# A change to a kernel

A Trainium2 kernel in raw Bass. Each change is traced through the code before it is run; then its result is given, and at the end why.

## The inputs

From the reference program:

~~~python
D_MODEL = 1024
BATCH = 1
SEQ = 512
DEPTH = 2
PLE_DIM = 256
HEAD_DIM = 64
SB_WIDTH = D_MODEL // 4
SB_HEADS = SB_WIDTH // HEAD_DIM
MLA_WIDTH = D_MODEL // 2
MLA_HEADS = MLA_WIDTH // HEAD_DIM
MLA_NOPE_DIM = 64
MLA_ROPE_DIM = 32
MLA_V_DIM = HEAD_DIM
MLA_Q_RANK = 384
MLA_KV_RANK = 256
CONV_WIDTH = D_MODEL // 4
CONV_K = 3
MIX_WIDTH = SB_WIDTH + MLA_WIDTH + CONV_WIDTH
IN_SIZES = (SB_WIDTH, SB_WIDTH, SB_WIDTH,
            MLA_Q_RANK, MLA_KV_RANK, MLA_ROPE_DIM,
            CONV_WIDTH, CONV_WIDTH, CONV_WIDTH)
IN_WIDTH = sum(IN_SIZES)
D_FF = 2816
Q_BLOCK = 128
ROPE_BASE = 10000.0
EPS = 1e-6
NEG_INF = -1e30
N_HEADS_A = 12
N_KV_A = 4
IDX_HEADS = 8
IDX_DIM = 64
IDX_ROPE_DIM = 32
TOPK_MAX = 256
DIL_PATTERNS = ((128, 1), (512, 4), (2048, 16))
HEADS_PER_DIL = 4
N_MEM_HEADS = 4
MEM_TOKENS = 256
D_FF_2 = ((8 * D_MODEL // 3 + 255) // 256) * 256
BLK = 128
ROPE_THETA = 10000.0
NEG = -1e30
A_IN = sum(A_SIZES)
B_IN = sum(B_SIZES)
def setup_inputs(seed=0):
    out = dict(first_inputs(seed))
    for name, value in second_inputs(seed + 1).items():
        if name != "x":
            out[name + "_2"] = value
    return out
def setup_inputs(seed=0):
    import zlib
    import numpy as np
    out = dict(_drawn_inputs(seed))
    spreads = {}
    factors = {'g_mla_q': 6.565,
     'g_mla_kv': 4.512,
     'g_ple_pre': 3.488,
     'l0_norm_mix_2': 7.922,
     'l0_norm_mem_2': 8.0,
     'l0_norm_ffn_2': 7.766,
     'l1_norm_mix_2': 8.0,
     'l1_norm_mem_2': 22.373,
     'l1_norm_ffn_2': 21.551}
    for name, (base, spread) in spreads.items():
        noise = np.random.default_rng([zlib.crc32(name.encode()), seed]).standard_normal(out[name].shape)
        drawn = base * np.exp(spread * noise) if base else spread * noise
        out[name] = __import__('jax').numpy.asarray(drawn.astype(out[name].dtype))
    for name, factor in factors.items():
        out[name] = (out[name] * factor).astype(out[name].dtype)
    return out
~~~

## The kernel

This version passes the check below. Parts that the changes do not touch are left out, as marked.

~~~python
from contextlib import ExitStack, contextmanager
import numpy as np
import concourse.bass as bass
from concourse import mybir
P = 128
D, S, DEPTH = 1024, 512, 2
KD = D // P
QB = S // P
PLE = 256
HD = 64
FF = 2816
KF = FF // P
# ... lines 13 to 40 left out
C_ID, C_TRI, C_ONEN, C_PMLA, C_PFULL, C_PIDX = range(0, 6 * P, P)
NC_F = 6 * P
M_STRICT, M_BAND, M_CAUSAL, M_DIL16 = 0, P, 2 * P, 3 * P
NM = 4 * P
# ... lines 45 to 70 left out
    def now(self, s):
        return self._value(s) + self.credit.get(s.name, 0)
# ... lines 73 to 86 left out
def program(nc, A, trips):
    ctx = ExitStack()
    at = [-(-nc.sbuf_base // 32) * 32]
    def region(n):
        o = at[0]
        at[0] += n
        assert at[0] <= nc.sbuf_usable_end, at[0]
# ... lines 94 to 103 left out
    slot_at = [region(8 * KB) for _ in range(RING)]
# ... lines 105 to 115 left out
    cf = sb("cf", [P, NC_F])
    mb = sb("mb", [P, NM], BF16)
    identb = sb("identb", [P, P], BF16)
# ... lines 119 to 146 left out
    VMEM = {"dsa": sb("VMEMa", [P, MB, 4 * HD], offset=ar + 80 * KB), "dil": sb("VMEMb", [P, MB, 4 * HD], offset=ar + 48 * KB)}
# ... lines 148 to 154 left out
    OH = {"dsa": sb("OHa", [P, KD, S], F32R, offset=ar + 56 * KB), "dil": sb("OHb", [P, KD // 2, S], F32R, offset=ar + 56 * KB), "mla": HH}
    OL = {"dsa": sb("OLa", [P, KD, S], F32R, offset=ar + 16 * KB), "dil": sb("OLb", [P, KD // 2, S], F32R, offset=ar + 64 * KB), "mla": HL}
    for kind in ("dsa", "dil"):
# ... lines 158 to 165 left out
    PRT = {"mla": sb("PRTa", [P, 4 * S], offset=SQo)}
    PRT["dsa"] = PRT["dil"] = PRT["mem_dsa"] = PRT["mem_dil"] = sb("PRTb", [P, 8 * S], offset=HHo)
# ... lines 168 to 175 left out
    PA, PB, PC, PD = (ctx.enter_context(nc.psum_tensor(f"ps{x}", [P, 2, S], F32)) for x in "ABCD")
    MS_Y, MS_X = PD[:, 0], PD[:, 1]
    credit = {}
    def sem(name, start=0):
        credit[name] = start
        return ctx.enter_context(nc.semaphore(name))
# ... lines 182 to 201 left out
    yb_ready = sem("yb_ready")
# ... lines 203 to 225 left out
    ident, tri, onen = cf[:, C_ID:C_ID + P], cf[:, C_TRI:C_TRI + P], cf[:, C_ONEN:C_ONEN + P]
# ... lines 227 to 232 left out
    def mla_rows():
        for c in range(MH // 2):
            for b in range(QB):
                for half in range(2):
                    h, n, cols = 2 * c + half, (b + 1) * P, slice(b * P, (b + 1) * P)
                    r, t = slice(64 * half, 64 * half + 64), slice(32 * (h % 4), 32 * (h % 4) + 32)
                    yield h, None, [(QM[r, c, cols], PROJ[r, c, 0:n], None, 0, 0, n),
                                    (QM[t, 4 + h // 4, cols], PROJ[t, C_KR, 0:n], mb[:, M_CAUSAL:M_CAUSAL + P], b * P, 0, n)], \
                        [VTM[:, j, h * HD:(h + 1) * HD] for j in range(b + 1)], cols
    def dsa_rows():
        for c in range(6):
            for b in range(QB):
                for half in range(2):
                    r = slice(64 * half, 64 * half + 64)
                    kv = 2 * (c // 3) + half
                    n = (b + 1) * P
                    yield 2 * c + half, PROJ[r, c, b * P:(b + 1) * P], \
                        [(PROJ[r, 6 + c // 3, 0:n], SEL[b][:, :], 0, 0, n)], \
                        [VT[:, 0, j, kv * HD:(kv + 1) * HD] for j in range(b + 1)], slice(b * P, (b + 1) * P)
    DIL_PAIRS = [(c, b) for c in range(2) for b in range(QB)]
    dil_bank = lambda j, x: (PA, PB)[j % 2][:, x]
    dil_first = lambda b: 0 if b > 0 else P
    dil_stat = lambda c, b, x: (2 * c + x) * QB + b
    dil_part = lambda b, g: slice(dil_first(b), 2 * P) if g == 0 else slice(2 * P, S)
    def dil_probs(j, x):
        i = 2 * j + x
        return (PR, PR2)[i // 8][:, i % 8 * S:(i % 8 + 1) * S]
    def dil_turns(j):
        b = DIL_PAIRS[j][1]
        return [(x, k) for x in range(2) for k in range(0 if b > 0 else 1, 4)]
    def dil_values(c, b, x, k):
        hc = slice((2 * c + x) * HD, (2 * c + x + 1) * HD)
        return (VT[:, 0, b - 1 + k, hc], slice(b * P, (b + 1) * P)) if k < 2 else (VT[:, k - 1, b, hc], slice(b, S, QB))
    dil_turned_at = lambda j, i: (j % 4 * 8 + i) * P
    dil_turn_bank = lambda t: (PC, PA)[t % 4 // 2][:, t % 2]
    def mem_rows(first_q, values):
        for c in range(2):
            for b in range(QB):
                for h in (2 * c, 2 * c + 1):
                    r = slice(64 * (h % 2), 64 * (h % 2) + 64)
                    yield h, PROJ[r, first_q + h // 2, b * P:(b + 1) * P], \
                        [(KVM[r, h // 2, :], None, 0, 0, MEM)], \
                        [values[:, j, h * HD:(h + 1) * HD] for j in range(MB)], slice(b * P, (b + 1) * P)
    CHUNKS = {"dsa": [10, 11, 12, 13, 14, 15] + list(range(10)) + [16, 17], "dil": list(range(IN_DIL))}
    QUERIES = {"dsa": [0, 1, 2, 3, 4, 5, 16, 17], "dil": [0, 1, 6, 7, 12, 13, 18, 19]}
    INDEX, MEMORY_ROUNDS = 8, 10
    index_weight_bank = PB[:, 0]
    logit_bank = lambda i: (PB, PC)[i % 4 // 2][:, i % 2]
    MASKED = MS_X[:, 0:P]
    MEMORY_AT = (8, 9, 12, 13)
    LOGITS = [(b, h) for b in range(1, QB) for h in range(IDXH)]
    RAN = {"mla": lambda: list(mla_rows()), "dsa": lambda: list(dsa_rows()),
           "mem_dsa": lambda: list(mem_rows(16, VMEM["dsa"])), "mem_dil": lambda: list(mem_rows(18, VMEM["dil"]))}
# ... lines 286 to 291 stand in the diff
        if which == "mem_dil":
            return PRM[:, i % 8 * MEM:(i % 8 + 1) * MEM]
        return PR[:, i % 8 * S:(i % 8 + 1) * S]
    def turned_slots(which):
        return PRT[which].shape[-1] // (2 * S)
    def turned(which, pair, block):
        at = pair % turned_slots(which) * 2 * S + block * P
        return PRT[which][:, at:at + P]
    def pair_blocks(pair):
        return len(pair[0][3]) + len(pair[1][3])
    def row_width(row):
        return max(seg[-2] + seg[-1] for seg in row[2])
    def groups(blocks):
        return [(g, min(4, blocks - g)) for g in range(0, blocks, 4)]
    def pairs_of(which):
        rows = RAN[which]()
        return [rows[i:i + 2] for i in range(0, len(rows), 2)]
    def rope_list(which):
        if which == "key":
            return [(PROJ[:, C_KR], P, tabM, C_PMLA)]
        if which == "idx":
            return [(PROJ[:, c], P, tabI, C_PIDX) for c in (14, 10, 11, 12, 13)]
        if which == "dsa":
            return [(PROJ[:, c], P, tabF, C_PFULL) for c in range(8)]
        return [(PROJ[:, 6 * g + c], P, tabF, C_PFULL) for g in range(3) for c in range(4)]
    def v_list(which):
        if which == "sb":
            return [([PROJ[:, C_SV + c, b * P:(b + 1) * P] for b in range(QB)], VT[:, 0, :, c * P:(c + 1) * P]) for c in range(2)]
        if which == "mla":
            return [([PROJ[:, C_SV + c, b * P:(b + 1) * P] for b in range(QB)], VTM[:, :, c * P:(c + 1) * P]) for c in range(4)]
        if which == "dsa":
            return [([PROJ[:, 8 + c, b * P:(b + 1) * P] for b in range(QB)], VT[:, 0, :, c * P:(c + 1) * P]) for c in range(2)]
        if which in ("mem_dsa", "mem_dil"):
            return [([KVM[:, 2 + c, b * P:(b + 1) * P] for b in range(MB)], VMEM[which[4:]][:, :, c * P:(c + 1) * P]) for c in range(2)]
        out = [([PROJ[:, 4 + c, b * P:(b + 1) * P] for b in range(QB)], VT[:, 0, :, c * P:(c + 1) * P]) for c in range(2)]
        for g in (1, 2):
            out += [([PROJ[:, 6 * g + 4 + c, b::QB] for b in range(QB)], VT[:, g, :, c * P:(c + 1) * P]) for c in range(2)]
        return out
    em_bank = lambda m: (PA if m < 2 else PB)[:, m % 2]
    ple_bank = lambda g: (PC, PA, PB, PC)[g // 2][:, g % 2]
    gate_bank = lambda m: (PA[:, 0], PA[:, 1], PC[:, 0])[m % 3]
    up_bank = lambda m: (PB[:, 0], PB[:, 1], PC[:, 1])[m % 3]
    mix_bank = lambda p: (PB, PC)[p // 2][:, p % 2] if p < 4 else PA[:, p % 2]
    gate_square = lambda m: YSS[:] if m == 0 else SQ[:, 1] if m == KD - 1 else MS_X
    SB_PAIRS = [(c, b) for c in range(2) for b in reversed(range(QB))]
# ... lines 337 to 339 left out
    sb_bank = lambda i: (PB, PA)[i // 2 % 2][:, i % 2, 0:sb_w(SB_UNITS[i][1])]
# ... lines 341 to 345 left out
    def _(sp):
# ... lines 347 to 352 left out
        def ring(pieces, lag=RING):
            nonlocal turn
            for _ in range(pieces):
# ... lines 356 to 360 left out
        def border():
# ... lines 362 to 365 left out
        def ffn():
            border()
# ... lines 368 to 370 left out
        with n.loop(DEPTH):
            ffn()
            border()
# ... lines 374 to 377 left out
            border()
        border()
# ... lines 380 to 382 left out
        for k in range(KD):
            sp.wait_ge(yb_ready, DEPTH * KD + k + 1)
# ... lines 385 to 387 left out
    def _(pool):
# ... lines 389 to 398 left out
        def ring(pieces, tiles=TILES):
            nonlocal turn
            for _ in range(pieces):
# ... lines 402 to 406 left out
        def border():
# ... lines 408 to 416 left out
        def ffn():
            border()
# ... lines 419 to 424 left out
            down()
        with n.loop(DEPTH):
            ffn()
            border()
            rounds(12)
            rounds(MH, KQ + KKV)
            rounds(KD)
            ffn()
            ring(RING)
            split(RING, TILES)
            split(RING + 1, TILES)
            n.full(hl_ready, KD)
            ring(RING)
        border()
        rounds(12)
        pool.wait_ge(ch_ready, n.now(ch_ready) + DEPTH * (KQ + KKV) + KD)
        for half in (slice(0, 4), slice(4, 8)):
            pool.tensor_tensor(NL[:, half], NRAW[:, half], NH[:, half], ALU.subtract).then_inc(cl_ready, 4)
        rounds(4 + KD)
        plain_ffn()
        n.full(hl_ready, KD)
        rounds(IN_DIL + 4 + KD // 2)
        plain_ffn()
    @block.tensor
    def _(pe):
        n = Counts(pe, credit, trips)
        pe.sem_inc(piece_used, AHEAD)
        taken = 0
        def next_slot():
            nonlocal taken
            taken += 1
            return (taken - 1) % RING
        def piece(slot, out, hi, lo, tiles, start=True, stop=True, cols=(0, P), first_tile=0, done=piece_used):
            for t in range(tiles):
                w = slice((first_tile + t) * P + cols[0], (first_tile + t) * P + cols[1])
                pe.matmul(out, WH[slot][:, w], hi[:, t], start=start and t == 0, stop=False)
                pe.matmul(out, WL[slot][:, w], hi[:, t], start=False, stop=False)
                mm = pe.matmul(out, WH[slot][:, w], lo[:, t], start=False, stop=stop and t == tiles - 1)
            if done is not None:
                mm.then_inc(done, 1)
        def chunk_high(slot, out, k):
            w = slice(k * P, (k + 1) * P)
            pe.matmul(out, WH[slot][:, w], HH[:, k], start=k == 0, stop=False)
            pe.matmul(out, WL[slot][:, w], HH[:, k], start=False, stop=False)
        def chunk_low(slot, out, k):
# ... lines 470 to 477 stand in the diff
                for slot, out in four[2:]:
                    chunk_high(slot, out, k)
                    chunk_low(slot, out, k)
            pe.wait_ge(w_split, n.full(w_split, 2))
            for k in range(KD):
                pe.wait_ge(hh_ready, n.full(hh_ready))
                for slot, out in four[:2]:
                    chunk_high(slot, out, k)
                if k > 0:
                    second_pair(k - 1)
                pe.wait_ge(hl_ready, n.full(hl_ready))
                for slot, out in four[:2]:
                    chunk_low(slot, out, k)
            second_pair(KD - 1)
        def first_by_chunk(out):
            slot = next_slot()
            pe.wait_ge(w_split, n.full(w_split))
            for k in range(KD):
                pe.wait_ge(hh_ready, n.full(hh_ready))
                pe.wait_ge(hl_ready, n.full(hl_ready))
                chunk_high(slot, out, k)
                chunk_low(slot, out, k)
        def whole(out, slot=None):
            slot = next_slot() if slot is None else slot
            pe.wait_ge(w_split, n.full(w_split))
            piece(slot, out, HH, HL, KD)
        def whole_around_mean_square(out, slot):
            pe.wait_ge(w_split, n.full(w_split))
            piece(slot, out, HH, HL, KD // 2, stop=False, done=None)
            mean_square_x()
            piece(slot, out, HH[:, KD // 2:], HL[:, KD // 2:], KD // 2, start=False, first_tile=KD // 2)
        def mean_square_x():
            pe.wait_ge(xsum_ready, n.full(xsum_ready))
            pe.matmul(MS_X, onen, Y[:, 0], start=True, stop=True).then_inc(xms_ready, 1)
        def ffn(normed=True, embedding=False):
            if normed:
                first_four((gate_bank(0), up_bank(0), gate_bank(1), up_bank(1)))
                whole_around_mean_square(gate_bank(2), RING)
                whole(up_bank(2), RING + 1)
            else:
                first_by_chunk(gate_bank(0))
                whole(up_bank(0))
                mean_square_x()
                for m in (1, 2):
                    whole(gate_bank(m))
# ... lines 523 to 535 left out
            with n.loop(2):
                for m in range(4):
                    output_room(normed)
                    for q, tiles in enumerate(DOWN):
                        pe.wait_ge(hid_ready, hid + 8 * q + tiles)
                        pe.wait_ge(w_split, n.full(w_split))
                        piece(next_slot(), PC[:, m % 2], HIDH[:, 8 * q:], HIDL[:, 8 * q:], tiles, q == 0, q == 2)
            if normed and not embedding:
                mean_square_y()
        def embed_and_gates():
            held = (next_slot(), next_slot())
            made, taken_before = n.now(em_done), n.now(pj_done)
            n.full(em_done, KD)
            def embed(m):
                if m >= 4:
                    pe.wait_ge(em_done, made + m - 1)
                piece(held[m // 4], em_bank(m), PH, PL, 2, first_tile=2 * (m % 4), done=piece_used if m % 4 == 3 else part_done)
            def third_gate(k):
                if k == 0:
                    pe.wait_ge(w_split, n.full(w_split))
                    pe.wait_ge(em_done, made + 2)
                chunk_high(RING, ple_bank(2), k)
                chunk_low(RING, ple_bank(2), k)
            pe.wait_ge(yss_step, n.full(yss_step, KD - 2))
            pe.matmul(MS_Y, onen, YSS[:], start=True, stop=False)
            pe.wait_ge(p_ready, n.full(p_ready, 2))
            pe.wait_ge(w_split, n.full(w_split, 2))
            embed(0)
            pe.wait_ge(ysq_ready, n.full(ysq_ready, KD))
            pe.matmul(MS_Y, onen, SQ[:, 1], start=False, stop=True).then_inc(ms_ready, 1)
            for m in range(1, 4):
                embed(m)
            pair = [(next_slot(), ple_bank(g)) for g in range(2)]
            pe.wait_ge(w_split, n.full(w_split, 2))
            for k in range(KD):
                pe.wait_ge(hh_ready, n.full(hh_ready))
                for slot, out in pair:
                    chunk_high(slot, out, k)
                if k >= 4:
                    third_gate(2 * k - 8)
                pe.wait_ge(hl_ready, n.full(hl_ready))
                for slot, out in pair:
                    chunk_low(slot, out, k)
                if k < 4:
                    embed(4 + k)
                else:
                    third_gate(2 * k - 7)
            pe.wait_ge(em_done, n.now(em_done))
            whole(ple_bank(3), RING + 1)
            mean_square_x()
            for g in range(4, KD):
# ... lines 587 to 592 stand in the diff
            if normed:
                pe.wait_ge(out_free, n.room(out_free))
            else:
                pe.wait_ge(x_ready, n.full(x_ready) - 2)
        def mean_square_y():
            pe.wait_ge(yss_step, n.full(yss_step, KD - 2))
            pe.matmul(MS_Y, onen, YSS[:], start=True, stop=False)
            pe.wait_ge(ysq_ready, n.full(ysq_ready, KD))
            pe.matmul(MS_Y, onen, SQ[:, 1], start=False, stop=True).then_inc(ms_ready, 1)
        def squares(k, width=S, out=MS_X, some=None):
            for i in some or range(k):
                pe.wait_ge(sq_ready, n.full(sq_ready))
                pe.matmul(out[:, 0:width], onen, SQ[:, i % 2, 0:width],
                          start=i == 0, stop=i == k - 1).then_inc(sq_used, 1)
        def project_mix():
            first_four([mix_bank(p) for p in range(4)])
            whole_around_mean_square(mix_bank(4), RING)
            whole(mix_bank(5), RING + 1)
            n.room(pj_done, 6)
            for p in range(6, IN_A):
                pe.wait_ge(pj_done, n.room(pj_done))
                whole(PA[:, p % 2])
                if p == 7:
                    squares(KQ, out=MS_Y)
                if p == 8:
                    squares(KKV, out=MS_X)
                    rotate(rope_list("key"))
                if p == SB_V_AT:
                    pe.wait_ge(rot_done, n.now(rot_done))
                    to_tokens("sb")
        def to_tokens(which):
            if which != "sb":
                pe.wait_ge(pj_done, n.now(pj_done))
                pe.wait_ge(rot_done, n.now(rot_done))
                pe.wait_ge(pt_done, n.now(pt_done))
            for v, tokens in enumerate(v_list(which)):
                to_token(tokens, v)
        def to_token(tokens, v):
            pe.wait_ge(vt_done, n.room(vt_done))
            for b, s in enumerate(tokens[0]):
                t = pe.transpose(PC[:, v % 2, b * P:(b + 1) * P], s, ident)
            t.then_inc(vt_ready, 1)
        def stick_breaking_and_latent_heads():
            def z(u):
                c, b = SB_PAIRS[u]
# ... lines 638 to 646 left out
                for x in range(2):
                    pe.matmul(sb_bank(2 * u + x)[:, 0:P], identb[:], mb[:, M_STRICT:M_STRICT + P], start=False, stop=True).then_inc(z_ready, 1)
            def r(i):
                c, b, x = SB_UNITS[i]
                pe.wait_ge(zsp_ready, n.full(zsp_ready))
                for k in range(b, QB):
                    o = sb_bank(i)[:, (k - b) * P:]
                    at = slice(sb_at(k), sb_at(k) + sb_w(k))
                    mm = pe.matmul(o, tri if k == b else onen, SBL[:, x, at], start=False, stop=k == QB - 1, skip_group_check=True)
# ... lines 656 to 665 left out
            def latent_pieces(m):
# ... lines 667 to 675 left out
                if m % 2 == 1:
                    piece(slot, PC[:, 0], CH, CL, KQ, done=None)
                    piece(slot, PC[:, 1], CH[:, KQ:], CL[:, KQ:], KKV, first_tile=KQ)
                else:
                    turned_queries = m // 2 < 2
                    piece(slot, PC[:, 0], CH[:, KQ:], CL[:, KQ:], KKV, done=None if turned_queries else piece_used)
                    if turned_queries:
                        piece(slot, PC[:, 1], CH, CL, KQ, first_tile=KKV)
            def turn_latents(c):
# ... lines 685 to 688 left out
                if c < 2:
                    n.room(rot_done)
                    pe.matmul(PD[:, 1], cf[:, C_PMLA:C_PMLA + P], QM[:, 4 + c], start=True, stop=True).then_inc(rot_ready, 1)
                pe.wait_ge(vt_done, n.now(vt_done))
                n.room(vt_done)
                for b, src in enumerate(v_list("mla")[c][0]):
                    t = pe.transpose(latent_value_bank(c)[:, b * P:(b + 1) * P], src, ident)
# ... lines 696 to 718 left out
        def rotate(ropes, first=0):
            for v, (src, rows, tab, perm) in enumerate(ropes):
                pe.wait_ge(rot_done, n.room(rot_done))
                pe.matmul(PC[0:rows, (first + v) % 2], cf[0:rows, perm:perm + rows], src[0:rows], start=True, stop=True).then_inc(rot_ready, 1)
        def dil_scores():
# ... lines 724 to 726 left out
            tokens = v_list("mem_dil") + v_list("dil")
            for j, (c, b) in enumerate(DIL_PAIRS):
# ... lines 729 to 739 left out
                for x in range(2):
                    pe.matmul(dil_bank(j, x)[:, dil_first(b):2 * P], identb[:], mb[:, M_BAND + dil_first(b):M_CAUSAL + P],
                              start=False, stop=True, skip_group_check=True)
                    mm = pe.matmul(dil_bank(j, x)[:, 2 * P:S], identb[:], mb[:, M_CAUSAL:M_DIL16 + P],
                                   start=False, stop=True, skip_group_check=True)
                mm.then_inc(s_ready, 1)
                to_token(tokens[j], j)
            n.full(p_exp, 2 * len(DIL_PAIRS))
        def dil_exchange():
            pe.wait_ge(xm_ready, n.full(xm_ready))
            for layout, at in ((0, E_TO_STEP), (1, E_TO_BLOCK)):
                mm = pe.matmul(MS_X[:, layout * P:(layout + 1) * P], exch[:, at:at + P], XM[:, layout].rearrange("p r n -> p (r n)"),
                               start=layout == 0, stop=layout == 1, skip_group_check=True)
            mm.then_inc(x_got, 1)
        def dil_weigh():
            base, out_base = n.now(pt_done), n.now(ol_ready)
            turns, weighed = 0, 0
            for j in range(len(DIL_PAIRS) + 2):
                if j < len(DIL_PAIRS):
                    blocks = dil_turns(j)
                    pe.wait_ge(p_norm, n.full(p_norm, 2))
                    for g, m in groups(len(blocks)):
                        pe.wait_ge(pt_done, base + max(turns - 3, 0))
                        for i, (x, k) in enumerate(blocks[g:g + m]):
                            t = pe.transpose(dil_turn_bank(turns)[:, i * P:(i + 1) * P], dil_probs(j, x)[:, k * P:(k + 1) * P], ident)
                        t.then_inc(pt_ready, 1)
                        turns += 1
                if j >= 2:
                    c, b = DIL_PAIRS[j - 2]
                    blocks = dil_turns(j - 2)
                    if j == 2:
                        pe.wait_ge(ol_ready, out_base)
                    weighed += len(groups(len(blocks)))
                    pe.wait_ge(pt_done, base + weighed)
                    for i in sorted(range(len(blocks)), key=lambda i: (blocks[i][1], blocks[i][0])):
                        x, k = blocks[i]
                        v, cols = dil_values(c, b, x, k)
                        at = dil_turned_at(j - 2, i)
                        mm = pe.matmul(PD[64 * x:64 * x + 64, c, cols], v, PRT["dil"][:, at:at + P], start=b == 0 and k == 1,
                                       stop=b == QB - 1 and k == 3, skip_group_check=True)
                    mm.then_inc(pv_done, 1)
            n.room(pt_done, turns)
            n.full(ol_ready, 2)
        def attend(which):
            pairs = pairs_of(which)
            ahead, late = ahead_of(which)
            pe.wait_ge(rot_done, n.now(rot_done))
            pe.wait_ge(vt_done, n.now(vt_done))
# ... lines 788 to 793 stand in the diff
                for s in range(last + 1):
                    for x, (h, q, segs, values, cols) in enumerate(pairs[j]):
                        qa, key, mask, at_mask, at_key, w = (q, *segs[s]) if q is not None else segs[s]
                        mm = pe.matmul(score_bank(which, 2 * j + x)[:, at_key:at_key + w], qa, key, start=s == 0,
                                       stop=s == last and mask is None, skip_group_check=True)
                for x, (h, q, segs, values, cols) in enumerate(pairs[j]):
                    for seg in segs:
                        mask, at_mask = seg[-4], seg[-3]
                        if mask is not None:
                            mm = pe.matmul(score_bank(which, 2 * j + x)[:, at_mask:at_mask + mask.shape[-1]], identb[:], mask,
                                           start=False, stop=True, skip_group_check=True)
                mm.then_inc(s_ready, 1)
            def turn_pair(j):
                nonlocal turns
                pe.wait_ge(p_norm, n.full(p_norm, 2))
                blocks = [probs(which, 2 * j + x)[:, b * P:(b + 1) * P] for x in range(2) for b in range(len(pairs[j][x][3]))]
                for g, m in groups(len(blocks)):
                    pe.wait_ge(pt_done, n.room(pt_done))
                    for b in range(m):
                        t = pe.transpose(PC[:, turns % 2, b * P:(b + 1) * P], blocks[g + b], ident)
                    t.then_inc(pt_ready, 1)
                    turns += 1
            def weigh(j):
                nonlocal weighed
                if j == 0:
                    pe.wait_ge(ol_ready, out_base)
                if j % 4 == 0 and j >= 8:
                    pe.wait_ge(ol_ready, out_base + j // 4 - 1)
                weighed += len(groups(pair_blocks(pairs[j])))
                pe.wait_ge(pt_done, turned_base + weighed)
                blocks = len(pairs[j][0][3])
                for b in range(blocks):
                    for x, (h, q, segs, values, cols) in enumerate(pairs[j]):
                        o = PD[64 * x:64 * x + 64, (h // 2) % 2, cols]
                        mm = pe.matmul(o, values[b], turned(which, j, x * blocks + b), start=b == 0, stop=b == blocks - 1,
                                       skip_group_check=True)
                mm.then_inc(pv_done, 1)
            for j in range(len(pairs) + late + 1):
                if j < len(pairs):
                    scores(j)
                if which == "mem_dil" and j == 1:
                    dil_exchange()
                if which == "mem_dil" and j == 6:
                    pe.wait_ge(x_taken, n.full(x_taken))
                if 0 <= j - late < len(pairs):
# ... lines 839 to 843 left out
        def out_projection(which, normed=True):
            pe.wait_ge(ol_ready, n.now(ol_ready))
            pe.wait_ge(pt_done, n.now(pt_done))
            with n.loop(KD // 4):
                for j in range(4):
                    output_room(normed)
                    pe.wait_ge(w_split, n.full(w_split))
                    piece(next_slot(), PC[:, j % 2], OH[which], OL[which], KD)
# ... lines 852 to 855 left out
        def next_piece(p, between=()):
            pe.wait_ge(pj_done, n.room(pj_done))
            pe.wait_ge(w_split, n.full(w_split))
            slot, at = next_slot(), 0
            for stop, then in (*between, (KD, None)):
                if stop > at:
                    piece(slot, PA[:, p % 2], HH[:, at:], HL[:, at:], stop - at, at == 0, stop == KD, first_tile=at,
                          done=piece_used if stop == KD else None)
                at = stop
                if then is not None:
                    then()
        def project_dsa():
# ... lines 868 to 875 left out
            def index_weights():
                pe.wait_ge(vt_done, n.room(vt_done))
                for b in range(QB):
                    t = pe.transpose(index_weight_bank[:, b * P:(b + 1) * P], PROJ[:, 15, b * P:(b + 1) * P], ident)
                t.then_inc(vt_ready, 1)
                pe.matmul(MASKED, identb[:], mb[:, M_CAUSAL:M_CAUSAL + P], start=True, stop=True).then_inc(mask_ready, 1)
            def rotate_chunk(c):
                src, rows, tab, perm = rope_list("dsa")[c]
# ... lines 884 to 887 left out
                pe.matmul(MS_Y, cf[:, perm:perm + P], src, start=True, stop=True).then_inc(rot_ready, 1)
# ... lines 889 to 902 left out
            memory_squares(3)
            pe.wait_ge(vt_done, n.now(vt_done))
            logits(0)
            for p in range(INDEX, INDEX + 4):
                i = 6 * (p - INDEX) + 2
                if p == INDEX:
                    pe.wait_ge(rot_done, n.now(rot_done))
                next_piece(p, ((2, lambda: logits(i)), (5, lambda: logits(i + 2))))
                if i + 4 < len(LOGITS):
                    logits(i + 4)
                rotate_chunk(p - INDEX)
            for p in range(INDEX + 4, IN_DSA):
                next_piece(p)
                if p - INDEX < 8:
                    rotate_chunk(p - INDEX)
            pe.wait_ge(lr_used, used + len(LOGITS))
        def project_dil():
            first_by_chunk(PB[:, 0])
            whole(PB[:, 1])
            mean_square_x()
            n.room(pj_done, 2)
            ropes = rope_list("dil")
            for p in range(2, IN_DIL):
                next_piece(p)
                g, c = p // 6, p % 6
                if g < 3 and c >= 4:
                    rotate(ropes[4 * g + 2 * (c - 4):4 * g + 2 * (c - 4) + 2])
                if 4 <= p < 8:
                    memory_squares(p - 4)
        def memory_heads():
            pe.wait_ge(ch_ready, n.full(ch_ready, KD))
            pe.wait_ge(cl_ready, n.full(cl_ready, KD))
            for c in range(4):
                pe.wait_ge(pj_done, n.room(pj_done))
                pe.wait_ge(w_split, n.full(w_split))
                piece(next_slot(), PA[:, c % 2, 0:MEM], NH, NL, KD)
        pe.wait_ge(cf_in, 16)
        with n.loop(DEPTH):
            ffn()
            n.full(x_ready, KD)
            project_mix()
            stick_breaking_and_latent_heads()
            n.full(ol_ready, 4)
            attend("mla")
            out_projection("mla")
# ... lines 948 to 953 stand in the diff
            if kind == "dsa":
                project_dsa()
                memory_heads()
                to_tokens("mem_dsa")
                to_tokens("dsa")
                attend("mem_dsa")
                pe.wait_ge(sel_ready, n.full(sel_ready, QB))
                attend("dsa")
            else:
                project_dil()
                memory_heads()
                dil_scores()
                attend("mem_dil")
                dil_weigh()
            if kind == "dsa":
                out_projection("dsa", False)
            else:
                pe.wait_ge(ol_ready, n.now(ol_ready))
                pe.wait_ge(pt_done, n.now(pt_done))
                for m in range(KD):
                    output_room(False)
                    if m % 2 == 0:
                        pe.wait_ge(w_split, n.full(w_split))
                        held = next_slot()
                    piece(held, PC[:, m % 2], OH["dil"], OL["dil"], 4, first_tile=4 * (m % 2), done=piece_used if m % 2 else part_done)
            ffn(False)
        mean_square_x()
    @block.scalar
    def _(act):
        n = Counts(act, credit, trips)
        def load(dst, src, s):
            act.dma_start(dst, src).then_inc(s, 16)
        act.sem_inc(out_free, 2)
        act.sem_inc(vt_done, 2)
        load(VALL[:], A["vec"], vec_in)
        for k in range(0, KD, 2):
            load(X[:, k:k + 2], A["x"][:, k:k + 2], x_in[k // 2])
        load(cf[:], A["cf"], cf_in)
        load(MRAW[:], A["mask"], consts_in)
        def tables_for(what):
            act.nop(nofuse=True)
            if what == LOG_EXP:
                act.preload_act_table_set(what)
            else:
                act.preload_act_table(what)
# ... lines 999 to 1027 left out
        def squares(chunks, bank, size, out, extra=0.0, w=S):
# ... lines 1029 to 1032 left out
            rstd(bank, out, size, rc_ready, extra, w)
# ... lines 1034 to 1060 left out
        def outputs(pieces, tabs=()):
            if tabs:
                tables_for(ACT.Sin)
            for m in range(KD):
# ... lines 1065 to 1067 left out
                act.activation(SQ[:, m % 2], PC[:, m % 2], ACT.Square).then_inc(ysq_ready, 1)
                act.activation(Y[:, m], PC[:, m % 2], ACT.Copy).then_inc(out_free, 1)
# ... lines 1070 to 1083 left out
        def to_token(tokens, v):
            src, dst = tokens
            act.wait_ge(vt_ready, n.full(vt_ready))
            bank = PC[:, v % 2, 0:len(src) * P].rearrange("p (b c) -> p b c", c=P)
            act.activation(dst, bank, ACT.Copy).then_inc(vt_done, 1)
        def dil_exponentials():
            tokens = v_list("mem_dil") + v_list("dil")
            for j, (c, b) in enumerate(DIL_PAIRS):
                act.wait_ge(nm_ready, n.full(nm_ready))
                for x in range(2):
                    at = dil_stat(c, b, x)
                    for g in range(2):
                        part = dil_part(b, g)
                        ins = act.activation(dil_probs(j, x)[:, part], dil_bank(j, x)[:, part], ACT.Exp, bias=ST[:, g, 0, at:at + 1],
                                             accum_out=ST[:, g, 1, at:at + 1])
# ... lines 1099 to 1103 left out
        def dil_weigh():
            used_base, turns = n.now(pv_done), 0
            for j in range(len(DIL_PAIRS) + 2):
                if j < len(DIL_PAIRS):
                    if j >= 4:
                        act.wait_ge(pv_done, used_base + j - 3)
                    for g, m in groups(len(dil_turns(j))):
                        at = dil_turned_at(j, g)
                        act.wait_ge(pt_ready, n.full(pt_ready))
                        act.activation(PRT["dil"][:, at:at + m * P], dil_turn_bank(turns)[:, 0:m * P], ACT.Copy).then_inc(pt_done, 1)
                        turns += 1
                if j >= 2 and (j - 1) % 4 == 0:
                    c = (j - 2) // 4
                    act.wait_ge(pv_done, used_base + j - 1)
                    act.activation(OH["dil"][:, c], PD[:, c], ACT.Copy).then_inc(oh_ready, 1)
            n.full(pv_done, len(DIL_PAIRS))
        def stick_breaking():
# ... lines 1121 to 1134 left out
            for u in range(len(SB_PAIRS) + 1):
# ... lines 1136 to 1140 left out
                if u % 2 == 0 and u < MH:
                    act.wait_ge(vt_ready, n.full(vt_ready))
                    act.activation(v_list("mla")[u // 2][1], latent_value_bank(u // 2).rearrange("p (b c) -> p b c", c=P),
# ... lines 1144 to 1150 left out
        def attend(which):
            pairs = pairs_of(which)
            ahead, late = ahead_of(which)
# ... lines 1154 to 1161 left out
            def copy_turned(j):
# ... lines 1163 to 1166 left out
                for g, m in groups(pair_blocks(pairs[j])):
                    at = j % slots * 2 * S + g * P
                    act.wait_ge(pt_ready, n.full(pt_ready))
                    act.activation(PRT[which][:, at:at + m * P], PC[:, turns % 2, 0:m * P], ACT.Copy).then_inc(pt_done, 1)
                    turns += 1
            for j in range(len(pairs) + late + 1):
                if which == "mem_dil" and j == 3:
# ... lines 1174 to 1186 left out
        with n.loop(DEPTH) as layer:
# ... lines 1188 to 1200 left out
            attend("mla")
# ... lines 1202 to 1207 left out
            for m in range(KD + 1):
# ... lines 1209 to 1212 left out
                if m > 0:
                    act.wait_ge(yb_ready, n.full(yb_ready))
# ... lines 1215 to 1221 left out
        for kind in ("dsa", "dil"):
            pieces = IN_DSA if kind == "dsa" else IN_DIL
# ... lines 1224 to 1227 left out
            load(*((tabI[:], saved["I"]) if kind == "dsa" else (exch[:], A["exch"])), late_in)
            act.wait_ge(mem_in, n.full(mem_in, 16))
            squares([NRAW[:, k] for k in range(KD)], MS_Y, D, YSS, w=MEM)
            def memory_high(k):
                gain = w_col((W_MEM0 if kind == "dsa" else W_MEM1) + k)
                if kind == "dsa":
# ... lines 1234 to 1238 left out
            if kind == "dsa":
# ... lines 1240 to 1242 left out
                for i, (b, h) in enumerate(LOGITS):
                    bank = logit_bank(i)[:, 0:(b + 1) * P]
                    act.wait_ge(lg_ready, n.full(lg_ready))
                    act.activation(bank, bank, ACT.Relu).then_inc(lr_ready, 1)
# ... lines 1247 to 1251 left out
            if kind == "dsa":
                to_tokens("mem_dsa")
                to_tokens("dsa")
                attend("mem_dsa")
                attend("dsa")
            else:
                dil_exponentials()
                attend("mem_dil")
                dil_weigh()
            n.full(piece_used, KD if kind == "dsa" else KD // 2)
            pre_norm(lambda k: w_col((W_FFN0 if kind == "dsa" else W_FFN1) + k))
            ffn(False)
            pre_norm((lambda k: w_col(W_MIX1 + k)) if kind == "dsa" else None)
    @block.vector
    def _(dve):
# ... lines 1267 to 1299 left out
        def plain_residual(per, gain):
# ... lines 1301 to 1316 left out
            for m in range(KD):
# ... lines 1318 to 1321 left out
                dve.tensor_tensor(X[:, m], X[:, m], PC[:, m % 2], ALU.add).then_inc(x_ready, 1)
# ... lines 1323 to 1330 left out
        def ffn(normed=True, embedding=False):
            dve.wait_ge(rs_ready, n.full(rs_ready))
            def hidden(m, at):
# ... lines 1334 to 1342 left out
                dve.tensor_tensor(HIDL[:, at].rearrange("p a n -> p (a n)"), US[:, j],
                                  HIDH[:, at].rearrange("p a n -> p (a n)"), ALU.subtract).then_inc(hid_ready, 1)
# ... lines 1345 to 1366 left out
        def project_mix():
# ... lines 1368 to 1374 left out
            for p in range(IN_A):
# ... lines 1376 to 1382 left out
                if p >= 12:
                    for _ in range(1 if p < 14 else 2):
                        convolution_step(step_at // 5, step_at % 5)
                        step_at += 1
        def stick_breaking_and_latent_heads():
# ... lines 1388 to 1393 left out
            def latent_pieces(m):
# ... lines 1395 to 1398 left out
                if m % 2 == 1:
                    dve.tensor_tensor(QM[:, c], PC[:, 0], RY[:], ALU.mult)
                    ins = dve.tensor_tensor(PROJ[:, c], PC[:, 1], YSS[:], ALU.mult)
                else:
                    if c < 2:
                        dve.tensor_tensor(QM[:, 4 + c], PC[:, 1], RY[:], ALU.mult)
                    ins = dve.tensor_tensor(PROJ[:, C_SV + c], PC[:, 0], YSS[:], ALU.mult)
# ... lines 1406 to 1422 left out
        def low_of(src, c, which="mla"):
# ... lines 1424 to 1444 left out
        def turn(ropes, bank=None, first=0):
            for v, (src, rows, tab, perm) in enumerate(ropes):
                dve.wait_ge(rot_ready, n.full(rot_ready))
                got = (PC[:, (first + v) % 2] if bank is None else bank)[0:rows]
# ... lines 1449 to 1457 left out
        def attend(which, half_rounds=0):
            pairs = pairs_of(which)
            ahead, late = ahead_of(which)
# ... lines 1461 to 1466 left out
            def peak(j):
                at = 2 * j % 8
                w = row_width(pairs[j][0])
                dve.wait_ge(s_ready, n.full(s_ready))
                dve.tensor_reduce(stat[:, at:at + 2, 0:1], (PA, PB)[j % 2][:, :, 0:w], AX.X, ALU.max,
                                  negate=True).then_inc(nm_ready, 2)
            def normalize(j):
                at = 2 * j % 8
                dve.wait_ge(p_exp, n.full(p_exp, 2))
                step(dve.reciprocal(stat[:, at:at + 2, 2:3], stat[:, at:at + 2, 1:2]))
                for x, row in enumerate(pairs[j]):
                    p = probs(which, 2 * j + x)[:, 0:row_width(row)]
                    dve.tensor_scalar(p, p, stat[:, at + x, 2:3], None, ALU.mult).then_inc(p_norm, 1)
            for j in range(len(pairs) + late + 1):
                if which == "mem_dil" and j in (1, 2, 4):
# ... lines 1482 to 1491 left out
        def dil_peaks():
            for j, (c, b) in enumerate(DIL_PAIRS):
                both = ST[:, :, 0].rearrange("p g (h b) -> p h g b", b=QB)[:, 2 * c:2 * c + 2, :, b:b + 1]
                banks = (PA, PB)[j % 2][:, :, :].rearrange("p x (g n) -> p x g n", g=2)
# ... lines 1496 to 1531 left out
        def dil_normalize():
            for j, (c, b) in enumerate(DIL_PAIRS):
                for x in range(2):
                    at = dil_stat(c, b, x)
                    for g in range(2):
                        p = dil_probs(j, x)[:, dil_part(b, g)]
                        ins = dve.tensor_scalar(p, p, XF[:, g, at:at + 1], None, ALU.mult)
                    ins.then_inc(p_norm, 1)
            for c in range(2):
                low_of(PD[:, c], c, "dil")
        def take(kind, p):
            m = CHUNKS[kind][p]
            dve.wait_ge(piece_used, n.full(piece_used))
            dve.scalar_tensor_tensor(out=PROJ[:, m], in0=mix_bank(p) if kind == "dsa" or p < 2 else PA[:, p % 2],
# ... lines 1546 to 1548 left out
        def memory_low(kind, some=range(KD)):
            for k in some:
                dve.wait_ge(ch_ready, n.full(ch_ready))
                dve.scalar_tensor_tensor(out=NL[:, k], in0=NRAW[:, k], scalar=w_col((W_MEM0 if kind == "dsa" else W_MEM1) + k),
                                         in1=NH[:, k], op0=ALU.mult, op1=ALU.subtract).then_inc(cl_ready, 1)
        def take_memory(c):
# ... lines 1555 to 1557 left out
            dve.tensor_tensor(KVM[:, c], PA[:, c % 2, 0:MEM], YSS[:, 0:MEM], ALU.mult).then_inc(pj_done, 1)
# ... lines 1559 to 1607 left out
        for ins in (dve.memset(lnsc[:], float(np.log(MQ ** -0.5))),
                    dve.tensor_copy(mb[:], MRAW[:]), dve.tensor_copy(identb[:], ident)):
# ... lines 1610 to 1612 left out
        with n.loop(DEPTH) as layer:
# ... lines 1614 to 1624 left out
            attend("mla")
# ... lines 1626 to 1635 left out
            for m in range(KD + 1):
# ... lines 1637 to 1641 left out
                if m > 0:
                    dve.wait_ge(sg_ready, n.full(sg_ready))
                    dve.nop(nofuse=True)
                    dve.tensor_tensor(Y[:, m - 1], ple_bank(m - 1), PROJ[:, m - 1], ALU.mult).then_inc(yb_ready, 1)
                    n.full(yb_ready)
# ... lines 1647 to 1652 left out
        for kind in ("dsa", "dil"):
            dve.wait_ge(rs_ready, n.full(rs_ready))
            if kind == "dsa":
# ... lines 1656 to 1664 left out
                dve.tensor_copy(SEL[0][:], mb[:, M_CAUSAL:M_CAUSAL + P]).then_inc(sel_ready, 1)
# ... lines 1666 to 1668 left out
                ropes = rope_list("dsa")
# ... lines 1670 to 1679 left out
                for p in range(INDEX + 4, IN_DSA):
                    turned_chunk = p - INDEX < 8
                    for _ in range(2 if turned_chunk else 3):
# ... lines 1683 to 1693 left out
                attend("dsa")
            else:
# ... lines 1696 to 1698 left out
                ropes = rope_list("dil")
# ... lines 1700 to 1716 left out
                attend("mem_dil")
                dil_normalize()
            plain_residual((1, 1) if kind == "dsa" else (0, 1), lambda k: w_col((W_FFN0 if kind == "dsa" else W_FFN1) + k))
            ffn(False)
            plain_residual((3, 3), (lambda k: w_col(W_MIX1 + k)) if kind == "dsa" else None)
        dve.wait_ge(rs_ready, n.full(rs_ready))
        for k in range(KD):
            dve.scalar_tensor_tensor(out=Y[:, k], in0=X[:, k], scalar=w_col(W_FINAL + k), in1=RS[:],
                                     op0=ALU.mult, op1=ALU.mult).then_inc(yb_ready, 1)
def constants():
    cf = np.zeros((P, NC_F), np.float32)
    k = np.arange(P)
    cf[k, C_ID + k] = 1
    cf[:, C_TRI:C_TRI + P] = -(k[:, None] >= k[None, :]).astype(np.float32)
    cf[:, C_ONEN:C_ONEN + P] = -1
    inv = np.zeros((P, 3), np.float32)
    for col, (c, starts, half) in enumerate(((C_PMLA, (0, 32, 64, 96), ROPE // 2), (C_PFULL, (0, 64), HD // 2), (C_PIDX, (0, 64), 16))):
        f = (np.float32(BASE) ** (-np.arange(half, dtype=np.float32) / np.float32(half))).astype(np.float32)
        for s in starts:
            for i in range(half):
                cf[s + half + i, c + s + i] = -1
                cf[s + i, c + s + half + i] = 1
# ... lines 1739 to 1750 left out
    return cf, inv, m, exch
def tiles(w, m, width=P):
    return w[:, m * P:m * P + width].reshape(-1, P, width).transpose(1, 0, 2)
def weight_stream(a):
    out = np.zeros((PIECES, P, TILES, P), np.float32)
    at = 0
    def put(*parts):
        nonlocal at
        t = 0
        for w in parts:
            out[at, :, t:t + w.shape[1], :w.shape[2]] = w
            t += w.shape[1]
        at += 1
# ... lines 1764 to 1771 left out
    for l in range(DEPTH):
# ... lines 1773 to 1784 left out
        heads = lambda w, at, some: tiles(w[:, some, at].reshape(w.shape[0], P), 0)
# ... lines 1786 to 1827 left out
    assert at == PIECES, (at, PIECES)
# ... lines 1829 to 1840 left out
def lay_out(a):
    chunks = lambda x: np.ascontiguousarray(x.T.reshape(-1, P, x.shape[0]).transpose(1, 0, 2))
    cf, inv, masks, exch = constants()
    p = a["p"][:, 0]
    return {"x": chunks(a["x"][0]), "w": weight_stream(a), "vec": vectors(a, inv), "cf": cf, "mask": masks, "exch": exch,
# ... lines 1846 to 1852 left out
def kernel(**inputs):
# ... lines 1854 to 1857 left out
    for _ in range(2):
# ... lines 1859 to 1863 left out
~~~

## The check

Each version is built for the chip and then run in the instruction-level simulator with its race detector on. The run must end, and the outputs must be finite and agree with the reference within bounds. A version can fail by a data race, a semaphore race, a deadlock, NaN or inf, wrong values, a read of memory that it has not written, or a refusal by the build. The simulator fills memory that was never written with NaN and refuses most reads of bytes that still belong to an earlier tile. The race detector takes semaphore waits and drains, with what follows from them, as order. Queue order serves between TensorE's matmuls and transposes, except in the row-tile case below; on another engine it does not order a compute instruction's write after an earlier compute instruction's read, whatever the distance. It also counts as data races, when nothing orders them, two engines on one PSUM bank and 32-partition quadrant, reads included; two matmuls from different row tiles of one tiling mode into one bank and quadrant; and two Pool instructions in which different Q7 cores both read or both write the same 16 partitions, the cores being counted from each operand's start partition. A wait on an engine's compute instruction covers its earlier compute instructions. Most reads of SBUF or PSUM bytes last written under another tensor's name are refused, padding included.

## Change 1, to the kernel above

~~~diff
--- before.py
+++ after.py
@@ -286,6 +286,7 @@
     O_AT = {"mla": 2, "dsa": 0, "dil": 0, "mem_dsa": 6, "mem_dil": 2}
     def ahead_of(which):
         return 2, 3
+    KEPT = {"border": 12, "gated": 14, "mla": 6, "dsa": 10, "dil": 10}
     def score_bank(which, i):
         return (PA, PB)[i % 4 // 2][:, i % 2]
     def probs(which, i):
@@ -470,8 +471,13 @@
             mm = pe.matmul(out, WH[slot][:, k * P:(k + 1) * P], HL[:, k], start=False, stop=k == KD - 1)
             if k == KD - 1:
                 mm.then_inc(piece_used, 1)
+        def keep_clock(bank, products):
+            for _ in range(products):
+                pe.matmul(bank, identb[:], mb[:], start=True, stop=True)
         def first_four(outs):
             four = [(next_slot(), out) for out in outs]
+            if "border" in KEPT:
+                keep_clock(outs[0], KEPT["border"])
             def second_pair(k):
                 if k == 0:
                     pe.wait_ge(w_split, n.full(w_split, 2))
@@ -587,6 +593,7 @@
                 if g >= 6:
                     pe.wait_ge(yb_ready, n.now(yb_ready) + g - 5)
                 whole(ple_bank(g))
+            pe.wait_ge(yb_ready, n.now(yb_ready) + 3)
             n.full(yb_ready, KD)
             n.room(pj_done, KD)
         def output_room(normed):
@@ -788,6 +795,8 @@
             exp_base, out_base, turned_base = n.now(p_exp), n.now(ol_ready), n.now(pt_done)
             turns, weighed = 0, 0
             def scores(j):
+                if j == ahead and which in KEPT:
+                    keep_clock(PC[:, 0], KEPT[which])
                 if j >= ahead or which == "mem_dil":
                     pe.wait_ge(p_exp, exp_base + 2 * (j - ahead) + 2)
                 last = len(pairs[j][0][2]) - 1
@@ -948,6 +957,7 @@
             ffn(embedding=True)
             n.full(x_ready, 2 * KD)
             embed_and_gates()
+            keep_clock(PA[:, 0], KEPT["gated"])
             mean_square_y()
             n.full(x_ready, KD)
         for kind in ("dsa", "dil"):
~~~

### Trace

1. The diff, hunk by hunk.
 - `KEPT` is a new dict of counts: border 12, gated 14, mla 6, dsa 10, dil 10.
 - `keep_clock(bank, products)` issues matmuls of `identb` [128,128] and `mb` [128,512], both bf16, into one fp32 bank, with no increment.
 - `first_four` calls it on `outs[0]` before any wait.
 - `embed_and_gates` gains a wait on `yb_ready` at now+3.
 - `scores(j)` calls it on `PC[:, 0]` when `j == ahead`, for "mla" and "dsa".
 - After `embed_and_gates()`, 14 products go to `PA[:, 0]`.

2. Operand legality. `NM = 4 * P` gives 512 columns, so the output is 512 fp32 = 2 KiB, one bank. Both operands are bf16 in SBUF and TensorE writes PSUM. The form matches the mask products already issued with `identb[:]`. Nothing is refused here.

3. The gated call: is `PA[:, 0]` still being read? `ple_bank(2)` is `PA[:, 0]`, since g//2 = 1 selects PA and g%2 = 0. DVE reads it in `dve.tensor_tensor(Y[:, m - 1], ple_bank(m - 1), ...).then_inc(yb_ready, 1)` with m-1 = 2, the third increment. The g = 6 and 7 waits cover only 1 and 2 increments. The new `n.now(yb_ready) + 3` stands before `n.full(yb_ready, KD)`, so its base is the old one and it covers chunk 2. ACT's gate read comes before that through `sg_ready`, which DVE waits on. `em_bank(0)` was consumed before `pe.wait_ge(em_done, n.now(em_done))`. This closes on the added wait.

4. The border call in `project_mix`: `outs[0]` is `mix_bank(0)` = `PB[:, 0]`. The preceding ffn used it last as `up_bank(21)`, since 21 % 3 = 0. The down products wait on `hid_ready` at `hid + 8 * q + tiles`, reaching 22 at q = 2, and that increment sits on the last DVE operation of a hidden chunk. A wait on an engine's compute instruction covers its earlier compute instructions, so the bank's DVE read is covered. The down outputs use PC.

5. The border call in the second trip's `ffn()`: `gate_bank(0)` = `PA[:, 0]`, last written by the gated products and last read by chunk 2, which step 3 ordered. These PE writes to `PA[:, 0]` follow queue order. No new reader exists.

6. The attention calls: is `PC[:, 0]` still owed to a reader at j = 2? For "dsa", `attend("mem_dsa")` ends with `weigh` of its last pair, whose `pe.wait_ge(pt_done, turned_base + weighed)` covers every ACT copy from PC. For "mla", entry waits on `rot_done` and `vt_done`; the latent readers of `PC[:, 0]` signal in lines left out, so that point stays open. At j = 2 no pair turn is seen before `scores(2)`; the turn calls are in omitted lines 839-843, after `scores(j)` in the body.

7. Who writes `identb` and `mb` before their first read? Before the change the first printed PE reads were in the stick-breaking part, long after DVE results had been waited for. Now the PE program runs `pe.wait_ge(cf_in, 16)`, then `with n.loop(DEPTH): ffn()`. With `normed=True` the first call is `first_four(...)`. Its new lines run `keep_clock(PA[:, 0], 12)` ahead of `second_pair`'s definition and ahead of `pe.wait_ge(w_split, n.full(w_split, 2))`. So the first products follow only `cf_in`.

8. The writers are `dve.tensor_copy(mb[:], MRAW[:])` and `dve.tensor_copy(identb[:], ident)`. `MRAW` arrives by `load(MRAW[:], A["mask"], consts_in)`, issued on ACT after the `cf` load. Does `cf_in` imply either copy? No: it counts only the DMA into `cf`. The copy of `identb` needs `cf` itself, so it cannot precede that arrival, and PE is released by the same arrival. `mb` additionally needs `MRAW`, whose DMA is separate and later. The Trainium skill's DMA page says only the full completion semaphore shows landed data, and that separate DMAs are unordered.

9. Timeline of trip one: `cf` lands and PE issues product 1 immediately. DVE then has `mb` and `identb` to copy, `mb` coming first in the printed tuple and depending on `MRAW`. Product 1 therefore reads bytes of both tensors that no instruction has written. The results in `PA[:, 0]` are discarded by the later `start=True` of `chunk_high`, so wrong outputs are unlikely; the operand read is the fault. The same pair is also unordered, read against DVE write, and would count as a data race once DVE writes.

10. Later trips and calls find both tensors written, so only the first border call fails. No semaphore count changes, because `keep_clock` increments nothing and the added wait has a target within the eight `yb_ready` increments, so a deadlock is not introduced.

11. Weighing: the only firm fault is the first trip's unguarded read of `identb` and `mb`. It is reached within the first TensorE instructions, and on the expected schedule the read precedes the writes. The forecast is a read of never-written memory, with a report of the same pair as a data race the close alternative.

Verdict before the run: it reads memory that it has not written, or goes out of bounds (chance of passing: 5 in 100).

### Result

The version read memory that it had not written, or went out of bounds.

~~~text
RuntimeError: Attempt to read data for sbuf tensor identb_61 (id: 18) accessed memory that's uninitialized
~~~

## Trying a fix

Steps 7 to 9 found this fault: the message's `identb_61`, uninitialized, is `identb`, read by the first `keep_clock` product with `mb` after only `cf_in`. TensorE needs a completion signal behind both DVE copies; waiting once before its loop serves every call.

~~~diff
--- before.py
+++ after.py
@@ -201,4 +201,5 @@
     gu_free = sem("gu_free")
     yb_ready = sem("yb_ready")
+    kept_ready = sem("kept_ready")
     pj_done = sem("pj_done", 2)
     vt_ready, vt_done = sem("vt_ready"), sem("vt_done", 2)
@@ -947,4 +948,5 @@
                 piece(next_slot(), PA[:, c % 2, 0:MEM], NH, NL, KD)
         pe.wait_ge(cf_in, 16)
+        pe.wait_ge(kept_ready, 1)
         with n.loop(DEPTH):
             ffn()
@@ -1616,6 +1618,8 @@
         dve.wait_ge(cf_in, 16)
         dve.wait_ge(consts_in, 16)
-        for ins in (dve.memset(lnsc[:], float(np.log(MQ ** -0.5))),
-                    dve.tensor_copy(mb[:], MRAW[:]), dve.tensor_copy(identb[:], ident)):
+        made = (dve.memset(lnsc[:], float(np.log(MQ ** -0.5))),
+                dve.tensor_copy(mb[:], MRAW[:]), dve.tensor_copy(identb[:], ident))
+        dve.memset(MS_X[:, 0:1], 0.0).then_inc(kept_ready, 1)
+        for ins in made:
             ins.then_inc(dve_step, 1)
             n.full(dve_step)
~~~

The new DVE `memset` follows both copies, so its increment covers them, and TensorE waits before any matmul. Its PSUM column precedes every TensorE write and takes no new space. The count reaches 1 once, outside the loops. The risks are left-out DVE setup that likely does not wait on TensorE, and the point about `PC[:, 0]` that step 6 left open for the latent readers. Both look smaller than the gain. Chance of passing: 82 in 100.

The patched version passed the check.

The run confirms the order from both DVE copies through `kept_ready` to TensorE; the patched version was not run on a chip. This cures the fault with the needed order and keeps all the products. It gives up TensorE's start on `cf_in` alone, which now also waits for the mask copy, and adds one `memset` and one semaphore. The forecast guessed at left-out DVE setup, and the pass shows no deadlock there.

## Why change 1 failed

The deciding rule, no read of never-written memory, comes from the check's text. It holds for an operand even where its product is discarded.

In the passing kernel the first printed reads of `identb` come in the stick-breaking part. By then TensorE has waited for `hid_ready`, an increment on a DVE compute instruction issued after the copies, and such a wait covers that engine's earlier compute instructions.

A chip would likely be unharmed (not run): the garbage stays in `PA[:, 0]`, and `chunk_high` with `start=k == 0` covers the same 512 columns. The PSUM page of the Trainium skill says such a first matmul clears the bits and overwrites.

The trace in hindsight. The forecast was right. Steps 7 and 8 decided it, and both hold. Step 4's "reaching 22 at q = 2" rests on `DOWN`, which is left out, though `KF` is 22. Step 6 left the latent readers of `PC[:, 0]` open for "mla". The failing run does not settle that; the patched version passes with the six products still going into that bank at that point. Steps 4 and 5 skip the border call of `ffn(embedding=True)`. The data race on the same pair, raised in step 9, is absent from the patched version, where TensorE's reads wait for an increment behind both DVE writes.

To carry over. When filler matmuls are added ahead of a kernel's first waits, check that every operand, even one whose product is discarded, is written by something an already-passed wait covers; a constant copied on another engine is not covered by the wait for its source's DMA.
